# A change to a kernel

A Trainium2 kernel in Tile for eight cores. Each change is traced through the code before it is run; then its result is given, and at the end why.

## The inputs

From the reference program:

~~~python
D_MODEL = 1024
BATCH = 1
SEQ = 2048
DEPTH = 1
N_MIXERS = 4
EPS = 1e-6
Q_BLOCK = 128
CHUNK = 64
ML_HEADS = 8
ML_DV = D_MODEL // ML_HEADS
ML_DQK = D_MODEL // (2 * ML_HEADS)
SB_HEADS = 16
SB_DH = D_MODEL // SB_HEADS
FX_HEADS = 16
FX_DH = D_MODEL // FX_HEADS
GLA_HEADS = 4
GLA_DK = D_MODEL // (2 * GLA_HEADS)
GLA_DV = D_MODEL // GLA_HEADS
GLA_RANK = 16
GLA_TAU = 16.0
D_FF = ((8 * D_MODEL + 3 * 256 - 1) // (3 * 256)) * 256
ML_IN = 2 * ML_HEADS * ML_DQK + 2 * ML_HEADS * ML_DV + 2 * ML_HEADS
SB_IN = 3 * SB_HEADS * SB_DH
FX_IN = 4 * FX_HEADS * FX_DH + FX_HEADS
GLA_IN = 2 * GLA_HEADS * GLA_DK + 2 * GLA_HEADS * GLA_DV + GLA_RANK
kernel_name = 'hybrid_mlstm_stickbreak_fox_gla_trunk'
_drawn_inputs = setup_float32
def setup_float32(seed: int = 0) -> dict:
    key = jax.random.key(0)
    keys = jax.random.split(key, 26)
    f32 = jnp.float32
    def nrm(i, shape, scale):
        return jax.random.normal(keys[i], shape, f32) * scale
    n_ml = len(range(0, DEPTH, N_MIXERS))
    n_sb = len(range(1, DEPTH, N_MIXERS))
    n_fx = len(range(2, DEPTH, N_MIXERS))
    n_gla = len(range(3, DEPTH, N_MIXERS))
    d = D_MODEL
    ml_b_if = jnp.concatenate([
        jnp.broadcast_to(nrm(10, (n_ml, ML_HEADS), 0.1), (n_ml, ML_HEADS)),
        jnp.linspace(3.0, 6.0, ML_HEADS, dtype=f32)[None, :] + nrm(11, (n_ml, ML_HEADS), 0.1)], axis=-1)
    return {
        'x': nrm(0, (BATCH, SEQ, d), 1.0),
        'mix_norm_g': 1.0 + nrm(1, (DEPTH, d), 0.05),
        'ffn_norm_g': 1.0 + nrm(2, (DEPTH, d), 0.05),
        'ffn_w_gate': nrm(3, (DEPTH, d, D_FF), d ** -0.5),
        'ffn_w_up': nrm(4, (DEPTH, d, D_FF), d ** -0.5),
        'ffn_w_down': nrm(5, (DEPTH, D_FF, d), D_FF ** -0.5),
        'ml_w_in': nrm(6, (n_ml, d, ML_IN), d ** -0.5),
        'ml_b_if': ml_b_if,
        'ml_norm_g': 1.0 + nrm(7, (n_ml, ML_HEADS * ML_DV), 0.05),
        'ml_w_out': nrm(8, (n_ml, ML_HEADS * ML_DV, d), (ML_HEADS * ML_DV) ** -0.5),
        'sb_w_in': nrm(9, (n_sb, d, SB_IN), d ** -0.5),
        'sb_w_out': nrm(12, (n_sb, SB_HEADS * SB_DH, d), (SB_HEADS * SB_DH) ** -0.5),
        'fx_w_in': nrm(13, (n_fx, d, FX_IN), d ** -0.5),
        'fx_b_f': jnp.linspace(2.0, 5.0, FX_HEADS, dtype=f32)[None, :] + nrm(14, (n_fx, FX_HEADS), 0.1),
        'fx_q_norm_g': 1.0 + nrm(15, (n_fx, FX_DH), 0.05),
        'fx_k_norm_g': 1.0 + nrm(16, (n_fx, FX_DH), 0.05),
        'fx_w_out': nrm(17, (n_fx, FX_HEADS * FX_DH, d), (FX_HEADS * FX_DH) ** -0.5),
        'gla_w_in': nrm(18, (n_gla, d, GLA_IN), d ** -0.5),
        'gla_w_gate_up': nrm(19, (n_gla, GLA_RANK, GLA_HEADS * GLA_DK), GLA_RANK ** -0.5),
        'gla_b_gate': nrm(20, (n_gla, GLA_HEADS * GLA_DK), 0.1),
        'gla_norm_g': 1.0 + nrm(21, (n_gla, GLA_HEADS * GLA_DV), 0.05),
        'gla_w_out': nrm(22, (n_gla, GLA_HEADS * GLA_DV, d), (GLA_HEADS * GLA_DV) ** -0.5),
    }
def setup_float32(seed=0):
    import zlib
    import numpy as np
    out = dict(_drawn_inputs(seed))
    spreads = {}
    factors = {}
    for name, (base, spread) in spreads.items():
        noise = np.random.default_rng([zlib.crc32(name.encode()), seed]).standard_normal(out[name].shape)
        drawn = base * np.exp(spread * noise) if base else spread * noise
        out[name] = jnp.asarray(drawn.astype(out[name].dtype))
    for name, factor in factors.items():
        out[name] = (out[name] * factor).astype(out[name].dtype)
    return out
def setup_inputs():
    return {k: jnp.asarray(v).astype(jnp.bfloat16) for k, v in setup_float32(0).items()}
~~~

## The kernel

This version passes the check below.

~~~python
from contextlib import ExitStack
import numpy as np
import ml_dtypes
import concourse.bass as bass
from concourse import mybir
from concourse.libnrt import (
    PhysicalAddress,
    get_dma_mask_from_physical,
    logical_to_physical_core_id,
)
F32 = mybir.dt.float32
BF16 = mybir.dt.bfloat16
I32 = mybir.dt.int32
ACT = mybir.ActivationFunctionType
ALU = mybir.AluOpType
AX = mybir.AxisListType
ET = mybir.EngineType
N_CORES = 8
P = 128
D = 1024
KT = D // P
T = 256
NT = T // P
H = 8
DK = 64
DV = 128
FF = 2816
NF = FF // P
EPS = 1e-6
NEG = -1.0e30
VS = 130
LW = T + N_CORES + 1
NFIRST = 6
def input_shard_spec():
    return {"x": (None, ("core_a", "core_b", "hbm"), None)}
def _consts():
    c = np.zeros((P, 128 + 128 + H * 128 + 4 * 128), np.float32)
    c[:, 0:128] = np.eye(128)
    s, t = np.meshgrid(np.arange(128), np.arange(128), indexing="ij")
    c[:, 128:256] = np.where(s <= t, 0.0, NEG)
    for part in range(3):
        for h in range(H):
            row = 32 * part + h
            c[row, 256 + h * 128 : 256 + (h + 1) * 128] = 1.0
            base = 256 + H * 128 + (h // 2) * 128 + (h % 2) * 64
            c[row, base : base + 64] = 1.0
    return c.astype(ml_dtypes.bfloat16)
def _rank_masks():
    m = np.zeros((N_CORES, H, 2 * N_CORES), np.float32)
    for r in range(N_CORES):
        m[r, :, :N_CORES] = np.where(np.arange(N_CORES) < r, 0.0, NEG)
        m[r, :, N_CORES:] = np.where(np.arange(N_CORES) < r, 1.0, 0.0)
    return m
def kernel(tc, ins, outs):
    with tc.manual_schedule(engines={ET.PE, ET.Activation, ET.DVE, ET.Pool, ET.SP}):
        _body(tc, ins, outs)
def _body(tc, ins, outs):
    nc = tc.nc
    out = outs[0]
    groups = [list(range(N_CORES))]
    const_d = nc.inline_tensor(_consts(), name="const_tab")
    mask_d = nc.inline_tensor(_rank_masks(), name="rank_tab")
    x_v = ins["x"][0].rearrange("(t p) d -> p t d", p=P)
    w_in = ins["ml_w_in"][0].rearrange("(k p) n -> p k n", p=P)
    w_out = ins["ml_w_out"][0].rearrange("(k p) n -> p k n", p=P)
    w_g = ins["ffn_w_gate"][0].rearrange("(k p) n -> p k n", p=P)
    w_u = ins["ffn_w_up"][0].rearrange("(k p) n -> p k n", p=P)
    w_d = ins["ffn_w_down"][0].rearrange("(k p) n -> p k n", p=P)
    out_v = out[0].rearrange("(r t p) d -> p r t d", p=P, t=NT)
    with (
        tc.tile_pool(name="wts", bufs=12) as wp,
        tc.tile_pool(name="sb", bufs=1) as sb,
        tc.tile_pool(name="sm", bufs=2) as sm,
        tc.tile_pool(name="ps", bufs=1, space=bass.MemoryType.PSUM) as psum,
    ):
        V, S, G_, PE = nc.vector, nc.scalar, nc.gpsimd, nc.tensor
        mm = PE.matmul
        class Ring:
            count = 0
            def __init__(self, banks):
                self.banks, self.i = banks, 0
            def tile(self, shape, dtype, name, tag=None, at=None):
                if at is None:
                    at = self.banks[self.i % len(self.banks)]
                    self.i += 1
                Ring.count += 1
                return psum.tile(shape, dtype, name=name, tag="p%d" % Ring.count, offset=2048 * at)
        ps, pt = Ring(range(6)), Ring((6, 7))
        gn = sb.tile([KT, 2, P], BF16, name="gn")
        G_.dma_start(out=gn[:, 0, :], in_=ins["mix_norm_g"][0].rearrange("(k p) -> k p", p=P))
        G_.dma_start(out=gn[:, 1, :], in_=ins["ffn_norm_g"][0].rearrange("(k p) -> k p", p=P))
        bif = sb.tile([40, 1], BF16, name="bif")
        bsrc = ins["ml_b_if"][0].rearrange("(g h o) -> g h o", g=2, o=1)
        G_.dma_start(out=bif[0:H, :], in_=bsrc[0])
        G_.dma_start(out=bif[32:40, :], in_=bsrc[1])
        gath = sb.tile([H, N_CORES, 2], F32, name="gath")
        recv2 = sb.tile([P, 2, N_CORES, 2, DV + 1], BF16, name="recv2", tag="rh")
        recv = [recv2[:, i] for i in range(2)]
        exch = ExitStack()
        cc = exch.enter_context(
            tc.collective(replica_groups=groups, shared_outs=[gath[:], recv2[:]], sems=3, stream="g")
        )
        S.preload_act_table_set("natural_log_exp_and_others")
        x_sb = sb.tile([P, NT, D], BF16, name="x_sb")
        for t in range(NT):
            nc.sync.dma_start(out=x_sb[:, t, :], in_=x_v[:, t, :])
        cst = sb.tile([P, 128 + 128 + H * 128 + 4 * 128], BF16, name="cst")
        S.dma_start(out=cst[:, 0:128], in_=const_d[:, 0:128])
        wif = sb.tile([P, KT, 16], BF16, name="wif")
        S.dma_start(out=wif[:], in_=w_in[:, :, 3072:3088])
        warm = sb.tile([P, 256], BF16, name="warm", tag="PT")
        V.memset(warm[:], 0.5)
        epsc = sb.tile([P, 1], F32, name="epsc")
        V.memset(epsc[:], EPS)
        def walloc(kn, cn):
            return wp.tile([P, kn, cn], BF16, name="w", tag="w")
        def wfill(w, src, k0, c0, parts=1):
            kn, cn = w.shape[1], w.shape[2]
            step = kn // parts
            for i in range(parts):
                nc.sync.dma_start(
                    out=w[:, i * step : (i + 1) * step, :],
                    in_=src[:, k0 + i * step : k0 + (i + 1) * step, c0 : c0 + cn],
                )
            return w
        wk = wfill(walloc(8, 512), w_in, 0, 512, parts=2)
        wv = [wfill(walloc(8, 512), w_in, 0, 1024 + 512 * i) for i in range(2)]
        pid = nc.sync.partition_id()
        rmask = sb.tile([H, 2 * N_CORES], F32, name="rmask")
        nc.sync.dma_start(out=rmask[:], in_=mask_d[bass.ds(pid, 1), :, :].rearrange("a h c -> (a h) c"))
        ident = cst[:, 0:128]
        maskneg = cst[:, 128:256]
        sel = lambda h: cst[0:72, 256 + h * 128 : 256 + (h + 1) * 128]
        selp = lambda p: cst[0:72, 256 + H * 128 + p * 128 : 256 + H * 128 + (p + 1) * 128]
        wifp = sb.tile([P, KT, 40], BF16, name="wifp")
        G_.memset(wifp[:], 0.0)
        rows = sb.tile([64, T], F32, name="rows")
        G_.memset(rows[:], 0.0)
        zer8 = sb.tile([H, N_CORES], F32, name="zer8")
        G_.memset(zer8[:], 0.0)
        id32 = sb.tile([P, 128], F32, name="id32")
        G_.tensor_copy(id32[:], ident)
        G_.tensor_copy(wifp[:, :, 0:8], wif[:, :, 0:8])
        G_.tensor_copy(wifp[:, :, 32:40], wif[:, :, 8:16])
        bif32 = sb.tile([40, 1], F32, name="bif32")
        G_.tensor_copy(bif32[0:H, :], bif[0:H, :])
        G_.tensor_copy(bif32[32:40, :], bif[32:40, :])
        R3 = sb.tile([96, LW], BF16, name="R3")
        G_.memset(R3[:], 0.0)
        kz = sb.tile([P, H, T], BF16, name="kz", tag="kz")
        G_.memset(kz[:], 0.0)
        vaug = sb.tile([P, NT, H, VS], BF16, name="vaug", tag="vaug")
        G_.memset(vaug[:, :, :, DV : DV + 1], 1.0)
        Cb = sb.tile([P, 4, 2, DV + 1], BF16, name="Cb")
        G_.memset(Cb[:], 0.0)
        gT32 = sb.tile([P, 2 * KT], F32, name="gT32")
        gmix32 = gT32[:, 0:KT]
        gffn32 = gT32[:, KT : 2 * KT]
        pw = ps.tile([P, 256], F32, name="pw", tag="mm")
        def spin(n):
            for _ in range(n):
                mm(pw[:], warm[:, 0:128], warm[:], start=True, stop=True)
        spin(10)
        def rsqrt16(dst, src, n, tag):
            y = sm.tile([P, n], F32, name="y", tag=tag + "y")
            a = sm.tile([P, n], F32, name="a", tag=tag + "a")
            ti = sm.tile([P, n], I32, name="ti", tag=tag + "i")
            V.tensor_single_scalar(ti[:], src.bitcast(I32), 1, ALU.logical_shift_right)
            V.tensor_scalar(y[:].bitcast(I32), ti[:], -1.0, float(0x5F3759DF), ALU.mult, ALU.add)
            for sub, d in ((3.0, y[:]), (12.0, dst)):
                if n == 1:
                    V.scalar_tensor_tensor(a[:], y[:], src, y[:], ALU.mult, ALU.mult)
                else:
                    V.tensor_tensor(a[:], y[:], src, ALU.mult)
                    V.tensor_tensor(a[:], a[:], y[:], ALU.mult)
                V.scalar_tensor_tensor(d, a[:], sub, y[:], ALU.subtract, ALU.mult)
        uT = sb.tile([P, KT, T], BF16, name="uT", tag="uT")
        sq = sm.tile([P, D], BF16, name="sq", tag="sq", bufs=1)
        ss = sm.tile([P, 2], F32, name="ss")
        ssv = sm.tile([P, 2], F32, name="ssv")
        def sq_act(t):
            S.activation(sq[:, 0:512], x_sb[:, t, 0:512], ACT.Square, accum_out=ss[:, t : t + 1])
        def sq_dve(t):
            V.scalar_tensor_tensor(
                sq[:, 512:], x_sb[:, t, 512:], 1.0 / D, x_sb[:, t, 512:], ALU.mult, ALU.mult,
                accum_out=ssv[:, t : t + 1],
            )
        def g_transpose(i):
            tg = pt.tile([P, KT], BF16, name="tg", tag="tp")
            PE.transpose(tg[:], gn[:, i, :], ident[0:KT, 0:KT])
            return tg
        sq_dve(0)
        sq_act(0)
        for t in range(NT):
            for half in range(2):
                tp = ps.tile([P, 4, P], BF16, name="tp1", tag="mm")
                for j in range(4):
                    k = half * 4 + j
                    PE.transpose(tp[:, j, :], x_sb[:, t, k * P : (k + 1) * P], ident)
                if (t, half) == (0, 0):
                    tg = g_transpose(0)
                    V.tensor_copy(gmix32, tg[:])
                if half == 1:
                    spin(2 if t == 0 else 4)
                nv = 4 if half == 0 else (2 if t == 1 else 0)
                k0 = half * 4
                if nv:
                    V.tensor_tensor(
                        uT[:, k0 : k0 + nv, t * P : (t + 1) * P], tp[:, 0:nv, :],
                        gmix32[:, k0 : k0 + nv].unsqueeze(2).broadcast_to([P, nv, P]), ALU.mult,
                    )
                for j in range(nv, 4):
                    k = half * 4 + j
                    S.activation(
                        uT[:, k, t * P : (t + 1) * P], tp[:, j, :], ACT.Copy, scale=gmix32[:, k : k + 1]
                    )
        sq_dve(1)
        sq_act(1)
        ms2 = sm.tile([P, 2], F32, name="ms2")
        V.scalar_tensor_tensor(ms2[:], ss[:], 1.0 / D, ssv[:], ALU.mult, ALU.add)
        lnm = sm.tile([P, 2], F32, name="lnm")
        S.activation(lnm[:], ms2[:], ACT.Ln, bias=epsc[:])
        rs = sb.tile([P, 2], F32, name="rs")
        S.activation(rs[:], lnm[:], ACT.Exp, scale=-0.5)
        lnb = sm.tile([P, 2, 40], F32, name="lnb", bufs=1)
        V.tensor_copy(lnb[:], lnm[:].unsqueeze(2).broadcast_to([P, 2, 40]))
        nrs = sb.tile([P, 2], F32, name="nrs")
        V.tensor_scalar(nrs[:], rs[:], -1.0, None, ALU.mult)
        pif = ps.tile([40, T], F32, name="pif", tag="mm")
        for k in range(KT):
            mm(pif[:], wifp[:, k, :], uT[:, k, :], start=(k == 0), stop=(k == KT - 1))
        kT = sb.tile([P, 4, T], BF16, name="kT")
        pks = [ps.tile([P, T], F32, name="pk", tag="mm") for p in range(4)]
        prow = ps.tile([40, T], F32, name="prow", tag="mm")
        for half in range(2):
            for p in range(4):
                for k in range(4 * half, 4 * half + 4):
                    mm(pks[p][:], wk[:, k, p * P : (p + 1) * P], uT[:, k, :], start=(k == 0), stop=(k == KT - 1))
                if (half, p) == (0, 2):
                    for t in range(NT):
                        mm(prow[:, t * P : (t + 1) * P], lnb[:, t, :], id32[:], start=True, stop=True)
        tg = g_transpose(1)
        rsrow = sm.tile([40, T], F32, name="rsrow", bufs=1)
        S.activation(rsrow[:], prow[:], ACT.Exp, scale=-0.5)
        gl = rsrow
        V.tensor_tensor(gl[:], pif[:], rsrow[:], ALU.mult)
        abn = sm.tile([40, 2, T], F32, name="abn", bufs=1)
        ab, mn = abn[32:40, 0, :], abn[32:40, 1, :]
        S.activation(ab, gl[32:40, :], ACT.Abs, bias=bif32[32:40, :])
        S.activation(ab, ab, ACT.Exp, scale=-1.0)
        S.activation(ab, ab, ACT.Ln, bias=1.0)
        V.tensor_scalar(mn, gl[32:40, :], bif32[32:40, :], 0.0, ALU.add, ALU.min)
        lnr = sb.tile([H, T], F32, name="lnr")
        V.tensor_scalar(lnr[:], prow[0:H, :], -0.5, None, ALU.mult)
        Fc = sb.tile([H, T], F32, name="Fc")
        V.tensor_tensor_scan(Fc[:], mn, ab, 0.0, ALU.add, ALU.subtract)
        a_r = abn[0:H, 0, :]
        V.scalar_tensor_tensor(a_r, gl[0:H, :], bif32[0:H, :], Fc[:], ALU.add, ALU.subtract)
        Ml = sb.tile([H, T], F32, name="Ml")
        V.tensor_tensor_scan(Ml[:], a_r, a_r, NEG, ALU.max, ALU.max)
        gsend = sb.tile([H, 2], F32, name="gsend")
        V.tensor_copy(gsend[:, 0:1], Fc[:, T - 1 : T])
        V.tensor_copy(gsend[:, 1:2], Ml[:, T - 1 : T])
        V.tensor_tensor(rows[0:H, :], a_r, lnr[:], ALU.add)
        V.tensor_scalar(gffn32, tg[:], 1.0 / 16.0, None, ALU.mult)
        nA = sm.tile([H, 1], F32, name="nA")
        V.tensor_scalar(nA[:], Ml[:, T - 1 : T], -1.0, None, ALU.mult)
        inc = cc.remote_dma_broadcast_einops(gath[:], gsend[:], remote_sem=cc.sems[0], repeat="R p f -> S p R f")
        cc.wait_inc(cc.sems[0], inc, acquire=[gath[:]])
        wo = [walloc(8, 512), walloc(8, 512)]
        G_.memset(wo[0][:, 0, 0:1], 0.0)
        nc.sync.dma_start(out=cst[:, 128:], in_=const_d[:, 128:])
        for i in range(2):
            wfill(wo[i], w_in, 0, 2048 + 512 * i)
        for p in range(4):
            S.activation(kT[:, p, :], pks[p][:], ACT.Copy, scale=DK**-0.5)
            G_.tensor_copy(kz[0:64, 2 * p, :], kT[0:64, p, :])
            G_.tensor_copy(kz[64:128, 2 * p + 1, :], kT[64:128, p, :])
        S.activation(rows[32 : 32 + H, :], rows[0:H, :], ACT.Exp, bias=nA[:])
        aw = sb.tile([P, NT, 64], F32, name="aw")
        kw = sb.tile([P, NT, H, DK], BF16, name="kw")
        def vproj(i, t):
            pv = ps.tile([P, 512], F32, name="pv", tag="mm")
            for k in range(KT):
                mm(pv[:], uT[:, k, t * P : (t + 1) * P], wv[i][:, k, :], start=(k == 0), stop=(k == KT - 1))
            S.activation(
                vaug[:, t, 4 * i : 4 * i + 4, 0:DV], pv[:].rearrange("p (h e) -> p h e", h=4),
                ACT.Copy, scale=rs[:, t : t + 1],
            )
        csend = [sb.tile([P, 2, DV + 1], BF16, name="csend%d" % i) for i in range(2)]
        def states(i):
            for pp in range(2):
                p = 2 * i + pp
                pc = ps.tile([P, 2, DV + 1], F32, name="pc", tag="mm")
                for t in range(NT):
                    mm(
                        pc[:], kw[:, t, 2 * p : 2 * p + 2, :], vaug[:, t, 2 * p : 2 * p + 2, 0 : DV + 1],
                        start=(t == 0), stop=(t == NT - 1),
                    )
                V.tensor_copy(csend[i][0:64, pp, :], pc[0:64, 0, :])
                S.copy(csend[i][64:128, pp, :], pc[64:128, 1, :])
            inc = cc.remote_dma_broadcast_einops(
                recv[i].rearrange("p r a f -> p r (a f)"), csend[i][:].rearrange("p a f -> p (a f)"),
                remote_sem=cc.sems[1 + i], repeat="R p f -> S p R f",
            )
            cc.wait_inc(cc.sems[1 + i], inc, acquire=[recv[i]])
        vproj(0, 0)
        vproj(0, 1)
        inclF = sm.tile([H, N_CORES], F32, name="inclF")
        V.tensor_tensor_scan(inclF[:], gath[:, :, 0], zer8[:], 0.0, ALU.add, ALU.add)
        bj = sm.tile([H, N_CORES], F32, name="bj")
        V.tensor_tensor(bj[:], gath[:, :, 1], inclF[:], ALU.subtract)
        prv = sm.tile([H, N_CORES], F32, name="prv")
        pr = sm.tile([H, 1], F32, name="pr")
        V.scalar_tensor_tensor(
            prv[:], gath[:, :, 0], 1.0, rmask[:, N_CORES:], ALU.mult, ALU.mult, accum_out=pr[:]
        )
        V.tensor_tensor(bj[:], bj[:], gath[:, :, 0], ALU.add)
        V.tensor_tensor(bj[:], bj[:], rmask[:, 0:N_CORES], ALU.add)
        mx = sm.tile([H, 1], F32, name="mx")
        V.reduce_max(mx[:], bj[:], AX.X)
        V.tensor_scalar(mx[:], mx[:], 0.0, None, ALU.max)
        X = sb.tile([H, LW], F32, name="X")
        m_in = X[:, T + N_CORES : LW]
        V.tensor_tensor(m_in, pr[:], mx[:], ALU.add)
        V.tensor_scalar(X[:, T : T + N_CORES], bj[:], mx[:], None, ALU.subtract)
        nM = sb.tile([H, T], F32, name="nM")
        V.tensor_scalar(nM[:], Ml[:], m_in, -1.0, ALU.max, ALU.mult)
        V.tensor_tensor(X[:, 0:T], nM[:], lnr[:], ALU.add)
        tpf = pt.tile([P, NT, 64], F32, name="tpf", tag="tp")
        for t in range(NT):
            PE.transpose(tpf[:, t, :], rows[:, t * P : (t + 1) * P], id32[0:64, 0:64])
        V.tensor_copy(aw[:], tpf[:])
        for t in range(NT):
            tk = pt.tile([P, 4, P], BF16, name="tk", tag="tp")
            for p in range(4):
                PE.transpose(tk[:, p, :], kT[:, p, t * P : (t + 1) * P], ident)
            V.tensor_tensor(
                kw[:, t, :, :],
                tk[:].rearrange("p a (b d) -> p (a b) d", b=2),
                aw[:, t, 32 : 32 + H].unsqueeze(2).broadcast_to([P, H, DK]),
                ALU.mult,
            )
        vproj(1, 0)
        nmx = sb.tile([H, T], F32, name="nmx")
        r1 = sb.tile([H, LW], F32, name="r1")
        V.tensor_copy(R3[0:H, :], X[:])
        V.tensor_tensor(nmx[:], nM[:], Fc[:], ALU.subtract)
        V.tensor_tensor(r1[:], X[:], R3[0:H, :], ALU.subtract)
        V.tensor_scalar(nmx[:], nmx[:], 40.0, None, ALU.min)
        V.tensor_copy(R3[32 : 32 + H, :], r1[:])
        V.tensor_tensor(r1[:], r1[:], R3[32 : 32 + H, :], ALU.subtract)
        V.tensor_copy(R3[64 : 64 + H, :], r1[:])
        states(0)
        wq = walloc(8, 512)
        G_.memset(wq[:, 0, 0:1], 0.0)
        wfill(wq, w_in, 0, 0)
        ngb = sb.tile([P, D], BF16, name="ngb")
        nc.sync.dma_start(out=ngb[:], in_=ins["ml_norm_g"][0:1, :].broadcast_to([P, D]))
        vproj(1, 1)
        pbg = ps.tile([P, 4, N_CORES + 1], F32, name="pbg", tag="mm")
        for p in range(4):
            mm(pbg[:, p, :], selp(p), R3[0:72, T:LW], start=True, stop=True)
        mcol = sm.tile([P, 4], F32, name="mcol")
        V.tensor_copy(mcol[:], pbg[:, :, N_CORES])
        G = sb.tile([P, 4, N_CORES], F32, name="G")
        S.activation(G[:], pbg[:, :, 0:N_CORES], ACT.Exp)
        wi = sb.tile([P, 4, T], F32, name="wi", tag="u")
        pbs = []
        for p in range(4):
            if p % 2 == 0:
                pbs.append(ps.tile([P, 2, T], F32, name="pb", tag="mm"))
            mm(pbs[-1][:, p % 2, :], selp(p), R3[0:72, 0:T], start=True, stop=True)
        states(1)
        exch.close()
        for p in range(4):
            S.activation(wi[:, p, :], pbs[p // 2][:, p % 2, :], ACT.Exp, bias=mcol[:, p : p + 1])
        enr = sb.tile([H, T], F32, name="enr")
        S.activation(enr[:], nmx[:], ACT.Exp, scale=2.0)
        wout = [walloc(8, 512), walloc(8, 512)]
        G_.memset(wout[0][:, 0, 0:1], 0.0)
        for i in range(2):
            wfill(wout[i], w_out, 0, 512 * i)
        ff = []
        for f in range(0, 4, 4):
            ff.append((wfill(walloc(8, 4 * P), w_g, 0, f * P), wfill(walloc(8, 4 * P), w_u, 0, f * P)))
        acc = sb.tile([P, 4, DV + 1], F32, name="acc")
        tmp = sb.tile([P, DV + 1], F32, name="tmp")
        J = N_CORES - 1
        def combine(pairs):
            for p in pairs:
                V.tensor_scalar(acc[:, p, :], recv[p // 2][:, 0, p % 2, :], G[:, p, 0:1], None, ALU.mult)
            for j in range(1, J - 1):
                for p in pairs:
                    V.scalar_tensor_tensor(
                        acc[:, p, :], recv[p // 2][:, j, p % 2, :], G[:, p, j : j + 1], acc[:, p, :],
                        ALU.mult, ALU.add,
                    )
            for p in pairs:
                for hh in range(2):
                    r = slice(64 * hh, 64 * hh + 64)
                    V.scalar_tensor_tensor(
                        Cb[r, p, hh, :], recv[p // 2][r, J - 1, p % 2, :], G[r, p, J - 1 : J], acc[r, p, :],
                        ALU.mult, ALU.add,
                    )
        def combine_pool(p):
            G_.tensor_scalar(acc[:, p, :], recv[p // 2][:, 0, p % 2, :], G[:, p, 0:1], None, ALU.mult)
            for j in range(1, J):
                G_.tensor_scalar(tmp[:], recv[p // 2][:, j, p % 2, :], G[:, p, j : j + 1], None, ALU.mult)
                if j < J - 1:
                    G_.tensor_tensor(acc[:, p, :], acc[:, p, :], tmp[:], ALU.add)
            for hh in range(2):
                r = slice(64 * hh, 64 * hh + 64)
                G_.tensor_tensor(Cb[r, p, hh, :], acc[r, p, :], tmp[r, :], ALU.add)
        combine_pool(0)
        combine([1])
        og = sb.tile([P, NT, D], BF16, name="og")
        def oproj(t, i, at=None):
            po = ps.tile([P, 512], F32, name="po", at=at)
            for k in range(KT):
                mm(po[:], uT[:, k, t * P : (t + 1) * P], wo[i][:, k, :], start=(k == 0), stop=(k == KT - 1))
            no = sm.tile([P, 512], F32, name="no", tag="no", bufs=3)
            if t == 0:
                V.tensor_scalar(no[:], po[:], nrs[:, t : t + 1], 40.0, ALU.mult, ALU.min)
                return no
            return po, no
        def gate_in(t, po, no):
            S.activation(no[:], po[:], ACT.Exp, scale=nrs[:, t : t + 1])
            G_.tensor_scalar(no[:], no[:], 2.0e17, None, ALU.min)
        def gate(t, i, no, step):
            if step == 0:
                S.activation(no[:], no[:], ACT.Exp)
            elif step == 1:
                S.activation(no[:], no[:], ACT.Ln, bias=1.0)
            else:
                S.activation(og[:, t, i * 512 : (i + 1) * 512], no[:], ACT.Exp, scale=-1.0)
        def gate_g(t, i, eng):
            c = slice(i * 512, (i + 1) * 512)
            eng.tensor_tensor(og[:, t, c], og[:, t, c], ngb[:, c], ALU.mult)
        PT = sb.tile([P, H, T + P], BF16, name="PT", tag="PT")
        def decay(h):
            pd = ps.tile([P, T + P], F32, name="pd", tag="mm")
            mm(pd[:, 0:T], sel(h), R3[0:72, 0:T], start=True, stop=False)
            mm(pd[:, T:], sel(h), R3[0:72, P:T], start=False, stop=False)
            mm(pd[:, 0:P], ident, maskneg, start=False, stop=False)
            mm(pd[:, T:], ident, maskneg, start=False, stop=True)
            S.activation(PT[:, h, 0:T], pd[:, 0:T], ACT.Exp, bias=aw[:, 0, h : h + 1])
            S.activation(PT[:, h, T:], pd[:, T:], ACT.Exp, bias=aw[:, 1, h : h + 1])
        def scores(h):
            psx = ps.tile([P, T + P], F32, name="psx", tag="mm")
            mm(psx[:, 0:T], kz[:, h, 0:P], qT[:, h // 2, :], start=True, stop=False)
            mm(psx[:, T:], kz[:, h, P:T], qT[:, h // 2, P:T], start=False, stop=True)
            V.tensor_tensor(PT[:, h, :], psx[:], PT[:, h, :], ALU.mult)
        qT = sb.tile([P, 4, T], BF16, name="qT")
        qw = sb.tile([P, 4, T], BF16, name="qw")
        def qproj(p):
            pq = ps.tile([P, T], F32, name="pq", tag="mm")
            for k in range(KT):
                mm(pq[:], wq[:, k, p * P : (p + 1) * P], uT[:, k, :], start=(k == 0), stop=(k == KT - 1))
            S.copy(qT[:, p, :], pq[:])
        def inter(p):
            V.tensor_tensor(qw[:, p, :], qT[:, p, :], wi[:, p, :], ALU.mult)
        no = []
        no.append(oproj(0, 0))
        decay(0)
        decay(1)
        gate(0, 0, no[0], 0)
        no.append(oproj(0, 1))
        combine([2, 3])
        decay(2)
        decay(3)
        gate(0, 0, no[0], 1)
        qproj(0)
        decay(4)
        decay(5)
        gate(0, 0, no[0], 2)
        qproj(1)
        scores(0)
        scores(1)
        inter(0)
        decay(6)
        decay(7)
        qproj(2)
        scores(2)
        scores(3)
        inter(1)
        gate(0, 1, no[1], 0)
        qproj(3)
        scores(4)
        scores(5)
        inter(2)
        gate_g(0, 0, G_)
        scores(6)
        scores(7)
        inter(3)
        gate(0, 1, no[1], 1)
        gate(0, 1, no[1], 2)
        gate_g(0, 1, G_)
        enm = sb.tile([P, NT, H], F32, name="enm")
        for t in range(NT):
            tpf = pt.tile([P, H], F32, name="tpf", tag="tp")
            PE.transpose(tpf[:], enr[:, t * P : (t + 1) * P], id32[0:H, 0:H])
            V.tensor_copy(enm[:, t, :], tpf[:])
        phs = {}
        sqs = {}
        mss = {}
        def pv_tile(t, banks):
            sqs[t] = sm.tile([P, H, DV + 1], F32, name="sqh", tag="sqh", bufs=2)
            mss[t] = sm.tile([P, H], F32, name="ms", tag="ms")
            for p in range(4):
                ph = ps.tile([P, 2, DV + 1], F32, name="ph", at=banks[p])
                phs[t, p] = ph
                for hh in range(2):
                    h = 2 * p + hh
                    blocks = [(0, 0)] if t == 0 else [(0, P), (1, T)]
                    for bi, (s, c) in enumerate(blocks):
                        mm(
                            ph[:, hh, :], PT[:, h, c : c + P], vaug[:, s, h, 0 : DV + 1],
                            start=(hh == 0 and bi == 0), stop=False, skip_group_check=True,
                        )
                mm(
                    ph[:], qw[:, p, t * P : (t + 1) * P], Cb[:, p, :, :], start=False, stop=True,
                    skip_group_check=True,
                )
                S.activation(sqs[t][:, 2 * p : 2 * p + 2, :], ph[:], ACT.Square)
        def head_reduce(t, pairs):
            for p in pairs:
                V.reduce_sum(mss[t][:, 2 * p : 2 * p + 2], sqs[t][:, 2 * p : 2 * p + 2, 0:DV], AX.X)
        def head_scale(t):
            dd = sm.tile([P, H], F32, name="dd")
            V.tensor_tensor(dd[:], sqs[t][:, :, DV], enm[:, t, :], ALU.max)
            V.scalar_tensor_tensor(dd[:], dd[:], EPS * DV, mss[t][:], ALU.mult, ALU.add)
            sc = sm.tile([P, H], F32, name="sc")
            S.activation(dd[:], dd[:], ACT.Ln, scale=1.0 / DV)
            S.activation(sc[:], dd[:], ACT.Exp, scale=-0.5)
            return sc
        def head_apply_a(t, sc):
            hg = sm.tile([P, D], BF16, name="hg", tag="hg", bufs=2)
            for h in range(4):
                V.scalar_tensor_tensor(
                    hg[:, h * DV : (h + 1) * DV], phs[t, h // 2][:, h % 2, 0:DV], sc[:, h : h + 1],
                    og[:, t, h * DV : (h + 1) * DV], ALU.mult, ALU.mult,
                )
            return hg
        def head_apply_b(t, sc, hg):
            for h in range(4, H):
                src = phs[t, h // 2][:, h % 2, 0:DV]
                S.activation(hg[:, h * DV : (h + 1) * DV], src, ACT.Copy, scale=sc[:, h : h + 1])
            V.tensor_tensor(hg[:, 512:], hg[:, 512:], og[:, t, 512:], ALU.mult)
        h_sb = sb.tile([P, NT, D], F32, name="h_sb")
        u2 = sb.tile([P, NT, D], BF16, name="u2", tag="u")
        u2T = sb.tile([P, KT, T], BF16, name="u2T", tag="uT")
        ss2s = {}
        def hg_transpose(t, hg, banks):
            hgT = sm.tile([P, KT, P], BF16, name="hgT", bufs=2)
            for half in range(2):
                tp = ps.tile([P, 4, P], BF16, name="tp", at=banks[half])
                for j in range(4):
                    k = half * 4 + j
                    PE.transpose(tp[:, j, :], hg[:, k * P : (k + 1) * P], ident)
                V.tensor_copy(hgT[:, 4 * half : 4 * half + 4, :], tp[:])
            return hgT
        def w_out_half(t, hgT, i, at, mid=None, when=4):
            if i == 0:
                ss2s[t] = sm.tile([P, 2], F32, name="ss2")
            py = ps.tile([P, 512], F32, name="py", at=at)
            for k in range(KT):
                if k == when and mid:
                    mid()
                mm(py[:], hgT[:, k, :], wout[i][:, k, :], start=(k == 0), stop=(k == KT - 1))
            hs = h_sb[:, t, i * 512 : (i + 1) * 512]
            V.tensor_tensor(hs, py[:], x_sb[:, t, i * 512 : (i + 1) * 512], ALU.add)
            sq2 = sm.tile([P, 512], BF16, name="sq2", tag="sq", bufs=1)
            S.activation(sq2[:], hs, ACT.Square, accum_out=ss2s[t][:, i : i + 1])
        def rms2(t):
            ss2 = ss2s[t]
            sst = sm.tile([P, 2], F32, name="sst")
            V.tensor_scalar(sst[:, 0:1], ss2[:, 0:1], 1.0 / D, EPS, ALU.mult, ALU.add)
            V.scalar_tensor_tensor(sst[:, 1:2], ss2[:, 1:2], 1.0 / D, sst[:, 0:1], ALU.mult, ALU.add)
            rs2 = sm.tile([P, 1], F32, name="rs2")
            rsqrt16(rs2[:], sst[:, 1:2], 1, "n1")
            V.tensor_scalar(u2[:, t, 0:512], h_sb[:, t, 0:512], rs2[:], None, ALU.mult)
            S.activation(u2[:, t, 512:], h_sb[:, t, 512:], ACT.Copy, scale=rs2[:])
        def u2_transpose(t):
            for half in range(2):
                tp = pt.tile([P, 4, P], BF16, name="tp", tag="tp")
                for j in range(4):
                    k = half * 4 + j
                    PE.transpose(tp[:, j, :], u2[:, t, k * P : (k + 1) * P], ident)
                k0 = half * 4
                nv = 4 if half == 0 else 1
                V.tensor_tensor(
                    u2T[:, k0 : k0 + nv, t * P : (t + 1) * P], tp[:, 0:nv, :],
                    gffn32[:, k0 : k0 + nv].unsqueeze(2).broadcast_to([P, nv, P]), ALU.mult,
                )
                for j in range(nv, 4):
                    k = half * 4 + j
                    S.activation(
                        u2T[:, k, t * P : (t + 1) * P], tp[:, j, :], ACT.Copy, scale=gffn32[:, k : k + 1]
                    )
        po10, no10 = oproj(1, 0, at=4)
        pv_tile(0, (0, 1, 2, 3))
        gate_in(1, po10, no10)
        head_reduce(0, range(4))
        po11, no11 = oproj(1, 1, at=5)
        sc0 = head_scale(0)
        hg0 = head_apply_a(0, sc0)
        head_apply_b(0, sc0, hg0)
        gate_in(1, po11, no11)
        pv_tile(1, (6, 7, 4, 0))
        gate(1, 0, no10, 1)
        gate(1, 0, no10, 2)
        gate_g(1, 0, G_)
        head_reduce(1, [0])
        hgT0 = hg_transpose(0, hg0, (1, 2))
        head_reduce(1, [1, 2, 3])
        sc1 = head_scale(1)
        gate(1, 1, no11, 1)
        hg1 = head_apply_a(1, sc1)
        gate(1, 1, no11, 2)
        gate_g(1, 1, G_)
        head_apply_b(1, sc1, hg1)
        w_out_half(0, hgT0, 0, 3)
        hgT1 = []
        w_out_half(0, hgT0, 1, 5, mid=lambda: hgT1.append(hg_transpose(1, hg1, (1, 2))), when=6)
        S.preload_act_table_set("silu_and_others")
        rms2(0)
        w_out_half(1, hgT1[0], 0, 4)
        w_out_half(1, hgT1[0], 1, 0, mid=lambda: u2_transpose(0), when=6)
        hidT = sb.tile([P, NF, T], BF16, name="hidT", tag="rh")
        def ffn(f, c0, cn):
            wg, wu = ff[f // 4]
            j = f % 4
            pg = ps.tile([P, cn], F32, name="pg", tag="mm")
            for k in range(KT):
                mm(pg[:], wg[:, k, j * P : (j + 1) * P], u2T[:, k, c0 : c0 + cn], start=(k == 0), stop=(k == KT - 1))
            pu = ps.tile([P, cn], F32, name="pu", tag="mm")
            for k in range(KT):
                mm(pu[:], wu[:, k, j * P : (j + 1) * P], u2T[:, k, c0 : c0 + cn], start=(k == 0), stop=(k == KT - 1))
            sg = sm.tile([P, T], BF16, name="sg")
            S.activation(sg[:, 0:cn], pg[:], ACT.Silu)
            V.tensor_tensor(hidT[:, f, c0 : c0 + cn], pu[:], sg[:, 0:cn], ALU.mult)
        for f in range(4, NF, 4):
            n = min(4, NF - f)
            ff.append((wfill(walloc(8, n * P), w_g, 0, f * P), wfill(walloc(8, n * P), w_u, 0, f * P)))
        rms2(1)
        for f in range(NFIRST):
            if f == NFIRST - 1:
                u2_transpose(1)
            ffn(f, 0, P)
        for f in range(NFIRST):
            ffn(f, P, P)
        for f in range(NFIRST, NF):
            ffn(f, 0, T)
        wd = []
        for f in range(0, NF, 4):
            n = min(4, NF - f)
            wd.append(wfill(walloc(n, D), w_d, f, 0))
        pieces = [(0, 0, 512), (0, 512, 512), (1, 0, 512), (1, 512, 256), (1, 768, 256)]
        obs = []
        for i, (t, c0, cn) in enumerate(pieces):
            py = ps.tile([P, cn], F32, name="py2", tag="mm")
            for f in range(NF):
                mm(
                    py[:], hidT[:, f, t * P : (t + 1) * P], wd[f // 4][:, f % 4, c0 : c0 + cn],
                    start=(f == 0), stop=(f == NF - 1),
                )
            ob = sb.tile([P, cn], BF16, name="ob%d" % i, tag=("kz", "vaug", "PT", "ob3", "ob4")[i])
            V.tensor_tensor(ob[:], py[:], h_sb[:, t, c0 : c0 + cn], ALU.add)
            obs.append(ob)
        bufs = [wp.tile([P, N_CORES, cn], BF16, name="og_all", tag="w") for _, _, cn in pieces]
        with tc.collective(
            replica_groups=groups, shared_outs=[b[:] for b in bufs], sems=len(pieces), stream="o"
        ) as cc:
            for arm in tc.SwitchCoreId([ET.Pool, ET.SP], n=256):
                rank = arm.logical % N_CORES
                base = arm.logical - rank
                phys = [
                    logical_to_physical_core_id(base + r, arm.node_id_4, trn_type="TRN2") for r in range(N_CORES)
                ]
                if rank:
                    pa = PhysicalAddress.from_phys(phys[0], node_id=arm.node_id_4)
                    mask = get_dma_mask_from_physical(phys[rank], phys[0])
                    for i, (t, c0, cn) in enumerate(pieces):
                        cc.remote_dma(
                            bufs[i][:, rank, :], obs[i][:], remote_sem=cc.sems[i],
                            pid=pa.pnc, routing_id=pa.rid, dma_engine_mask=mask,
                        )
                else:
                    cc.wait_entry_barrier(synchronizes=[b[:] for b in bufs])
                    total = sum(
                        get_dma_mask_from_physical(phys[r], phys[0]).bit_count() for r in range(1, N_CORES)
                    )
                    for i, (t, c0, cn) in enumerate(pieces):
                        cc.wait_inc(cc.sems[i], total, acquire=[bufs[i][:]])
                        nc.sync.dma_start(out=out_v[:, 0, t, c0 : c0 + cn], in_=obs[i][:])
                        nc.sync.dma_start(out=out_v[:, 1:, t, c0 : c0 + cn], in_=bufs[i][:, 1:, :])
~~~

## The check

Each version is built for the chip and then run in the instruction-level simulator with its race detector on. The run must end, and the outputs must be finite and agree with the reference within bounds. A version can fail by a data race, a semaphore race, a deadlock, NaN or inf, wrong values, a read of memory that it has not written, or a refusal by the build. The simulator fills memory that was never written with NaN and refuses most reads of bytes that still belong to an earlier tile. Tile gives a tile its slot at its first write; tiles of one tag take their slots in the order in which the code first writes them, while other ready work may be reordered; a deadlock over slots is found when the kernel is built. The race detector takes semaphore waits and drains, with what follows from them, as order. Queue order serves between TensorE's matmuls and transposes, except in the row-tile case below; on another engine it does not order a compute instruction's write after an earlier compute instruction's read, whatever the distance. It also counts as data races, when nothing orders them, two engines on one PSUM bank and 32-partition quadrant, reads included; two matmuls from different row tiles of one tiling mode into one bank and quadrant; and two Pool instructions in which different Q7 cores both read or both write the same 16 partitions, the cores being counted from each operand's start partition. A wait on an engine's compute instruction covers its earlier compute instructions. Most reads of SBUF or PSUM bytes last written under another tensor's name are refused, padding included.

## Change 1, to the kernel above

~~~diff
--- before.py
+++ after.py
@@ -415,18 +415,18 @@
         combine_pool(0)
         combine([1])
         og = sb.tile([P, NT, D], BF16, name="og")
-        def oproj(t, i, at=None):
+        def oproj(t, i, at=None, mid=None, clamp=True):
             po = ps.tile([P, 512], F32, name="po", at=at)
             for k in range(KT):
+                if k == 4 and mid:
+                    mid()
                 mm(po[:], uT[:, k, t * P : (t + 1) * P], wo[i][:, k, :], start=(k == 0), stop=(k == KT - 1))
             no = sm.tile([P, 512], F32, name="no", tag="no", bufs=3)
-            if t == 0:
-                V.tensor_scalar(no[:], po[:], nrs[:, t : t + 1], 40.0, ALU.mult, ALU.min)
-                return no
+            if clamp:
+                gate_clamp(t, po, no)
             return po, no
-        def gate_in(t, po, no):
-            S.activation(no[:], po[:], ACT.Exp, scale=nrs[:, t : t + 1])
-            G_.tensor_scalar(no[:], no[:], 2.0e17, None, ALU.min)
+        def gate_clamp(t, po, no):
+            V.tensor_scalar(no[:], po[:], nrs[:, t : t + 1], 40.0, ALU.mult, ALU.min)
         def gate(t, i, no, step):
             if step == 0:
                 S.activation(no[:], no[:], ACT.Exp)
@@ -447,7 +447,7 @@
             S.activation(PT[:, h, 0:T], pd[:, 0:T], ACT.Exp, bias=aw[:, 0, h : h + 1])
             S.activation(PT[:, h, T:], pd[:, T:], ACT.Exp, bias=aw[:, 1, h : h + 1])
         def scores(h):
-            psx = ps.tile([P, T + P], F32, name="psx", tag="mm")
+            psx = px.tile([P, T + P], F32, name="psx")
             mm(psx[:, 0:T], kz[:, h, 0:P], qT[:, h // 2, :], start=True, stop=False)
             mm(psx[:, T:], kz[:, h, P:T], qT[:, h // 2, P:T], start=False, stop=True)
             V.tensor_tensor(PT[:, h, :], psx[:], PT[:, h, :], ALU.mult)
@@ -461,12 +461,18 @@
         def inter(p):
             V.tensor_tensor(qw[:, p, :], qT[:, p, :], wi[:, p, :], ALU.mult)
         no = []
-        no.append(oproj(0, 0))
+        no.append(oproj(0, 0)[1])
         decay(0)
         decay(1)
         gate(0, 0, no[0], 0)
-        no.append(oproj(0, 1))
+        no.append(oproj(0, 1)[1])
         combine([2, 3])
+        enm = sb.tile([P, NT, H], F32, name="enm")
+        for t in range(NT):
+            tpf = pt.tile([P, H], F32, name="tpf", tag="tp")
+            PE.transpose(tpf[:], enr[:, t * P : (t + 1) * P], id32[0:H, 0:H])
+            V.tensor_copy(enm[:, t, :], tpf[:])
+        ps.banks, px = (0, 1, 2, 3, 4), Ring((5, 6, 7))
         decay(2)
         decay(3)
         gate(0, 0, no[0], 1)
@@ -493,36 +499,28 @@
         scores(6)
         scores(7)
         inter(3)
-        gate(0, 1, no[1], 1)
-        gate(0, 1, no[1], 2)
-        gate_g(0, 1, G_)
-        enm = sb.tile([P, NT, H], F32, name="enm")
-        for t in range(NT):
-            tpf = pt.tile([P, H], F32, name="tpf", tag="tp")
-            PE.transpose(tpf[:], enr[:, t * P : (t + 1) * P], id32[0:H, 0:H])
-            V.tensor_copy(enm[:, t, :], tpf[:])
         phs = {}
         sqs = {}
         mss = {}
-        def pv_tile(t, banks):
+        for t in range(NT):
             sqs[t] = sm.tile([P, H, DV + 1], F32, name="sqh", tag="sqh", bufs=2)
             mss[t] = sm.tile([P, H], F32, name="ms", tag="ms")
-            for p in range(4):
-                ph = ps.tile([P, 2, DV + 1], F32, name="ph", at=banks[p])
-                phs[t, p] = ph
-                for hh in range(2):
-                    h = 2 * p + hh
-                    blocks = [(0, 0)] if t == 0 else [(0, P), (1, T)]
-                    for bi, (s, c) in enumerate(blocks):
-                        mm(
-                            ph[:, hh, :], PT[:, h, c : c + P], vaug[:, s, h, 0 : DV + 1],
-                            start=(hh == 0 and bi == 0), stop=False, skip_group_check=True,
-                        )
-                mm(
-                    ph[:], qw[:, p, t * P : (t + 1) * P], Cb[:, p, :, :], start=False, stop=True,
-                    skip_group_check=True,
-                )
-                S.activation(sqs[t][:, 2 * p : 2 * p + 2, :], ph[:], ACT.Square)
+        def pv(t, p, at):
+            ph = ps.tile([P, 2, DV + 1], F32, name="ph", at=at)
+            phs[t, p] = ph
+            for hh in range(2):
+                h = 2 * p + hh
+                blocks = [(0, 0)] if t == 0 else [(0, P), (1, T)]
+                for bi, (s, c) in enumerate(blocks):
+                    mm(
+                        ph[:, hh, :], PT[:, h, c : c + P], vaug[:, s, h, 0 : DV + 1],
+                        start=(hh == 0 and bi == 0), stop=False, skip_group_check=True,
+                    )
+            mm(
+                ph[:], qw[:, p, t * P : (t + 1) * P], Cb[:, p, :, :], start=False, stop=True,
+                skip_group_check=True,
+            )
+            S.activation(sqs[t][:, 2 * p : 2 * p + 2, :], ph[:], ACT.Square)
         def head_reduce(t, pairs):
             for p in pairs:
                 V.reduce_sum(mss[t][:, 2 * p : 2 * p + 2], sqs[t][:, 2 * p : 2 * p + 2, 0:DV], AX.X)
@@ -536,17 +534,18 @@
             return sc
         def head_apply_a(t, sc):
             hg = sm.tile([P, D], BF16, name="hg", tag="hg", bufs=2)
-            for h in range(4):
+            for h in range(4 + t):
                 V.scalar_tensor_tensor(
                     hg[:, h * DV : (h + 1) * DV], phs[t, h // 2][:, h % 2, 0:DV], sc[:, h : h + 1],
                     og[:, t, h * DV : (h + 1) * DV], ALU.mult, ALU.mult,
                 )
             return hg
         def head_apply_b(t, sc, hg):
-            for h in range(4, H):
+            c = (4 + t) * DV
+            for h in range(4 + t, H):
                 src = phs[t, h // 2][:, h % 2, 0:DV]
                 S.activation(hg[:, h * DV : (h + 1) * DV], src, ACT.Copy, scale=sc[:, h : h + 1])
-            V.tensor_tensor(hg[:, 512:], hg[:, 512:], og[:, t, 512:], ALU.mult)
+            V.tensor_tensor(hg[:, c:], hg[:, c:], og[:, t, c:], ALU.mult)
         h_sb = sb.tile([P, NT, D], F32, name="h_sb")
         u2 = sb.tile([P, NT, D], BF16, name="u2", tag="u")
         u2T = sb.tile([P, KT, T], BF16, name="u2T", tag="uT")
@@ -598,35 +597,49 @@
                     S.activation(
                         u2T[:, k, t * P : (t + 1) * P], tp[:, j, :], ACT.Copy, scale=gffn32[:, k : k + 1]
                     )
-        po10, no10 = oproj(1, 0, at=4)
-        pv_tile(0, (0, 1, 2, 3))
-        gate_in(1, po10, no10)
-        head_reduce(0, range(4))
-        po11, no11 = oproj(1, 1, at=5)
+        def pv0_late():
+            gate(0, 1, no[1], 1)
+            pv(0, 2, 2)
+            pv(0, 3, 3)
+            gate(0, 1, no[1], 2)
+            gate_g(0, 1, G_)
+            head_reduce(0, [0, 1, 2, 3])
+        pv(0, 0, 0)
+        pv(0, 1, 1)
+        po10, no10 = oproj(1, 0, at=4, mid=pv0_late, clamp=False)
         sc0 = head_scale(0)
+        gate_clamp(1, po10, no10)
         hg0 = head_apply_a(0, sc0)
+        po11, no11 = oproj(1, 1, at=5, clamp=False)
         head_apply_b(0, sc0, hg0)
-        gate_in(1, po11, no11)
-        pv_tile(1, (6, 7, 4, 0))
+        gate(1, 0, no10, 0)
         gate(1, 0, no10, 1)
+        gate_clamp(1, po11, no11)
+        pv(1, 0, 6)
+        pv(1, 1, 7)
         gate(1, 0, no10, 2)
         gate_g(1, 0, G_)
-        head_reduce(1, [0])
-        hgT0 = hg_transpose(0, hg0, (1, 2))
-        head_reduce(1, [1, 2, 3])
+        hgT0 = hg_transpose(0, hg0, (4, 5))
+        head_reduce(1, [0, 1])
+        pv(1, 2, 0)
+        pv(1, 3, 1)
+        head_reduce(1, [2, 3])
+        gate(1, 1, no11, 0)
         sc1 = head_scale(1)
         gate(1, 1, no11, 1)
         hg1 = head_apply_a(1, sc1)
         gate(1, 1, no11, 2)
-        gate_g(1, 1, G_)
+        gate_g(1, 1, V)
         head_apply_b(1, sc1, hg1)
-        w_out_half(0, hgT0, 0, 3)
+        w_out_half(0, hgT0, 0, 2)
         hgT1 = []
-        w_out_half(0, hgT0, 1, 5, mid=lambda: hgT1.append(hg_transpose(1, hg1, (1, 2))), when=6)
+        w_out_half(0, hgT0, 1, 3, mid=lambda: hgT1.append(hg_transpose(1, hg1, (4, 5))), when=6)
         S.preload_act_table_set("silu_and_others")
         rms2(0)
-        w_out_half(1, hgT1[0], 0, 4)
-        w_out_half(1, hgT1[0], 1, 0, mid=lambda: u2_transpose(0), when=6)
+        pt.banks = (4, 5)
+        ps.banks = (0, 1, 2, 3, 6, 7)
+        w_out_half(1, hgT1[0], 0, 6)
+        w_out_half(1, hgT1[0], 1, 7, mid=lambda: u2_transpose(0), when=6)
         hidT = sb.tile([P, NF, T], BF16, name="hidT", tag="rh")
         def ffn(f, c0, cn):
             wg, wu = ff[f // 4]
~~~

### Trace

1. The hunks, in diff order.
- `oproj` gains `mid` and `clamp`. `gate_in` (ScalarE Exp plus a Pool min) becomes `gate_clamp` (one VectorE op, PSUM to `no`).
- `scores` draws `psx` from a new ring `px`.
- `oproj(0, i)` now returns a pair. The `enm` block moves up, `ps.banks` becomes 0-4, and `px` is banks 5-7.
- The gate steps for (0,1) and the old `enm` block leave their former place. `pv_tile` splits into `pv(t, p, at)`, and `sqs`/`mss` tiles are created up front.
- `head_apply_a` covers heads 0..3+t and `head_apply_b` covers the rest.
- The driving sequence is reordered with new banks. `gate_g(1, 1, V)` replaces the Pool form. `pt.banks` becomes (4, 5) and `ps.banks` becomes (0, 1, 2, 3, 6, 7).

2. `gate_clamp`: `V.tensor_scalar(no[:], po[:], nrs[:, t : t + 1], 40.0, ALU.mult, ALU.min)`. One PSUM tensor input, an fp32 SBUF output and a [P,1] SBUF scalar; `nrs` is written for both t well before. Does the later Exp overflow? The value is at most 40, so Exp gives about 2.4e17, and Ln of 1 plus that is finite. Step 0 is needed for t = 1 now: `gate(1, 0, no10, 0)` and `gate(1, 1, no11, 0)` are both present, each after its clamp. For (1,0) the order is clamp, 0, 1, clamp of the other half, 2. The arithmetic is complete.

3. Tag `no`, `bufs=3`: four tiles, first written by the clamps in the order no00, no01, no10, no11. The fourth needs no00 released; its last access is `gate(0, 0, no[0], 2)`, long before `gate_clamp(1, po11, no11)`. There is no cycle here.

4. `px` in `scores` is a name of `_body`, bound by `ps.banks, px = (0, 1, 2, 3, 4), Ring((5, 6, 7))` before the first `scores(0)`. The ring takes 5, 6, 7, 5, 6, 7, 5, 6 for heads 0..7. Banks 6 and 7 last held the `tpf` tiles, which `V.tensor_copy(enm[:, t, :], tpf[:])` reads before. Bank 5 held an earlier `ps` tile; the `ps` tiles up to there are `pb`, `po` and `pd` and the like, all with their readers already issued in the code (`gate_clamp`, the `decay` activations, the `wi` activations). Each `psx` is read by its own multiply at once. No later reader holds an earlier bank.

5. Moved `enm`: it reads `enr`, written by `S.activation(enr[:], nmx[:], ACT.Exp, scale=2.0)` above `combine_pool(0)`. `id32` is written near the start. The move keeps the producer first.

6. `pv` banks, by hand.
- `pv(0, 0, 0)` and `pv(0, 1, 1)` use banks 0 and 1, and `po10` is at 4. The earlier occupants are `pd` and `pq` tiles, read by `decay` and `S.copy`.
- At k = 4, `pv0_late` runs `pv(0, 2, 2)` and `pv(0, 3, 3)` between matmuls of the open group in bank 4. The PSUM page of the Trainium skill says that `first_mm` clears only the bank it writes; banks 2 and 3 are not 4, so the partial sum stands.
- `po11` is at 5. `pv(1, 0, 6)` and `pv(1, 1, 7)` follow the last `psx` reads.
- `hg_transpose(0, hg0, (4, 5))`: `po10` and `po11` have both been clamped above it.
- `pv(1, 2, 0)` and `pv(1, 3, 1)`: phs[0,0] and phs[0,1] are last read by `head_apply_a(0)`, issued above.
- `w_out_half(0, hgT0, 0, 2)` and bank 3: phs[0,2] and phs[0,3] are last read by `head_apply_b(0)`, above.
- `w_out_half(1, ..., 6)` and 7: phs[1,0] and phs[1,1] were read by `head_apply_a(1)`. `u2_transpose(0)` uses banks 4 and 5 after the `hgT1` copies.
Every wait points backward in the code, so the bank map gives no deadlock.

7. Inside `pv0_late`, does the og half for t = 0 arrive in time? `gate(0, 1, no[1], 2)` writes og[:, 0, 512:1024], and `gate_g(0, 1, G_)` multiplies it. Step 0 of no[1] was issued between `inter(1)` and `qproj(3)`. `head_apply_a(0)` has `range(4 + 0)`, reading og[:, 0, 0:512], written by `gate(0, 0, no[0], 2)`. `head_apply_b(0)` has c = 512 and reads og[:, 0, 512:], written by then. For t = 0 all producers precede their readers.

8. `head_reduce(0, [0, 1, 2, 3])` follows all four Square writes of `sqs[0]`, and `head_scale(0)` comes after `oproj(1, 0, ...)` returns. For t = 1, the reduces for [0, 1] and [2, 3] follow their `pv` calls, and `head_scale(1)` follows both. No column is read early there.

9. The same question for t = 1 in `head_apply_a`. The loop is now `for h in range(4 + t)`, so t = 1 gives h = 0, 1, 2, 3, 4. At h = 4 the operands are phs[1, 2][:, 0, 0:128], sc[:, 4:5] and `og[:, t, h * DV : (h + 1) * DV]` = og[:, 1, 512:640]. Who writes og[:, 1, 512:640]? Only `gate(1, 1, ..., 2)`, through `S.activation(og[:, t, i * 512 : (i + 1) * 512], ...)` with i = 1, and then `gate_g(1, 1, V)`.

The order in the driving sequence is:
- `sc1 = head_scale(1)`
- `gate(1, 1, no11, 1)`
- `hg1 = head_apply_a(1, sc1)`
- `gate(1, 1, no11, 2)`
- `gate_g(1, 1, V)`

Step 1 writes only `no11`. So the h = 4 read stands before the first write of those 128 columns. Dependencies follow code order: the later write is ordered after this read, and nothing makes the read wait for the write.

10. Could those bytes hold anything valid? `og` is allocated once, in pool `sb` with `bufs=1`, under its own default tag `og`, which no other printed tile names. Its earlier writes are t = 0, both halves, and t = 1 columns 0:512 by `gate(1, 0, no10, 2)`. Columns 512:640 of t = 1 have had no writer; they hold the NaN fill.

Is the result replaced afterwards? `head_apply_b(1)` has c = 5 * 128 = 640 and starts at h = 5, so hg[:, 512:640] is not rewritten. It goes into `hg_transpose(1, hg1, (4, 5))` and, through `w_out_half(1, ...)`, as a contraction slice into every output column of tile 1. The old `range(4)` stopped at column 512 and never touched this half.

11. Remaining places, briefly. `gate_g(1, 1, V)` has two bf16 SBUF inputs over all partitions, legal on VectorE; `head_apply_b(1)` reads og[:, 1, 640:] after it. The later `ps` ring (0, 1, 2, 3, 6, 7) meets `py` tiles already read by the adds. `hg`, with `bufs=2`, has two tiles.

12. Weighing: banks, slots and order hold, but the h = 4 read of og[:, 1, 512:640] precedes its only writers on every schedule and on every core. It is a read of never-written memory, met before any NaN reaches the output. The forecast is a failure by an unwritten read, with NaN in the outputs as the same fault's other face.

Verdict before the run: it reads memory that it has not written, or goes out of bounds (chance of passing: 3 in 100).

### Result

The version read memory that it had not written, or went out of bounds.

~~~text
concourse.bass_interp.WorkerFailure: Worker process crashed during simulation: 1 (exit code 1), 2 (exit code 1), 3 (exit code 1), 4 (exit code 1), 5 (exit code 1), 6 (exit code 1), 7 (exit code 1), 8 (exit code 1)
Worker 1 raised RuntimeError: Attempt to read data for sbuf tensor og_496 (id: 73) accessed memory that's uninitialized
(The other workers' errors are in this exception's `raised`, and on stderr.)
~~~

## Trying a fix

Step 9 found it, with step 10: the uninitialized SBUF tensor `og_496` (id 73), reported by worker 1, is `og`, read at h = 4 in columns 512:640 of t = 1. All eight workers crashed. The repair must place both writers before `head_apply_a(1, sc1)`, which keeps `range(4 + t)`.

~~~diff
--- before.py
+++ after.py
@@ -628,7 +628,7 @@
         sc1 = head_scale(1)
         gate(1, 1, no11, 1)
-        hg1 = head_apply_a(1, sc1)
         gate(1, 1, no11, 2)
         gate_g(1, 1, V)
+        hg1 = head_apply_a(1, sc1)
         head_apply_b(1, sc1, hg1)
         w_out_half(0, hgT0, 0, 2)
~~~

The ScalarE write and the VectorE multiply of `og[:, 1, 512:]` now precede the h = 4 read, so it gets the finished gate. Neither moved call needs `hg1`, so no cycle arises, and no tile or bank changes. The remaining risk is a hidden fault: bank 0 holds `phs[1, 2]`, now read by VectorE at h = 4 and ScalarE at h = 5, but it is one tensor, whose same-bank accesses are serialized. A pass is likely. Chance of passing: 91 in 100.

The patched version passed the check.

The run confirms that the unwritten read is gone and shows no second fault; the patched version was not run on a chip. The patch cures the fault and keeps `range(4 + t)`. It gives up an overlap: the VectorE products of heads 0 to 3 at t = 1, which of `og` need only `og[:, 1, 0:512]`, now stand behind `gate(1, 1, no11, 2)` as well. Placing both calls between h = 3 and h = 4 would keep it (not run), so the repair did not have to put both writers before the whole of `head_apply_a(1, sc1)`, as the try says: before its h = 4 read is enough.

## Why change 1 failed

The rule comes from the message and the code order: in straight code like this, of the writes to a tile, Tile by itself makes a read wait only for those that stand before it in the code, and most reads of never-written bytes, this VectorE read among them, are refused. Before the change, `range(4)` ended the `og` read at column 511, and `head_apply_b` read the rest after the gate. A chip would be harmed as well: the code would multiply head 4 by whatever bytes lay there, and nothing later replaces that product (not run).

The trace in hindsight. The forecast was right; steps 9 and 10 decided it and hold. In step 4, "No later reader holds an earlier bank" rests on a partial list, but a walk of the ring bears it out: bank 5 last held the `pd` of `decay(0)`, which that call's own activations read. Step 11 is incomplete where it says that the later `ps` ring meets `py` tiles: banks 0 and 1 last held phs[1, 2] and phs[1, 3], whose reads in `head_apply_a(1)` and `head_apply_b(1)` also stand earlier in the code. The patched version keeps the bank map of steps 4 and 6 and passes, so the simulator bears that map out too.

To carry over. When a loop is widened, as here over heads to move work between engines, check for each added trip that every operand slice, here the gate in `og`, has its writer earlier in code order than the moved read.
